# A change to a kernel

A Trainium2 kernel in raw Bass. Each change is traced through the code before it is run; then its result is given, and at the end why.

## The inputs

From the reference program:

~~~python
D_MODEL = 1024
BATCH = 1
SEQ = 512
DEPTH = 2
CHUNK = 64
Q_BLOCK = 128
D_FF = 2816
EPS = 1e-6
ROPE_BASE = 10000.0
ROPE_DIM = 32
MLA_HEADS = 8
MLA_Q_RANK = 256
MLA_KV_RANK = 128
MLA_NOPE = 64
MLA_ROPE = ROPE_DIM
MLA_V = 64
GLA_HEADS = 4
GLA_DK = 32
GLA_DV = 64
GLA_GATE_RANK = 16
GLA_TAU = 16.0
RET_HEADS = 4
RET_DK = ROPE_DIM
RET_DV = 64
MLA_WIDTH = MLA_HEADS * MLA_V
GLA_WIDTH = GLA_HEADS * GLA_DV
RET_WIDTH = RET_HEADS * RET_DV
MIX_WIDTH = MLA_WIDTH + GLA_WIDTH + RET_WIDTH
IN_SPLITS = (
    MLA_Q_RANK, MLA_KV_RANK, MLA_ROPE,
    GLA_HEADS * GLA_DK, GLA_HEADS * GLA_DK, GLA_WIDTH,
    GLA_GATE_RANK, GLA_WIDTH,
    RET_HEADS * RET_DK, RET_HEADS * RET_DK, RET_WIDTH,
    RET_WIDTH,
)
D_IN = sum(IN_SPLITS)
kernel_name = "hybrid_mla_gla_retention_macaron"
_drawn_inputs = setup_inputs
def setup_inputs(seed: int = 0) -> dict:
    key = jax.random.key(seed)
    ks = jax.random.split(key, 24)
    f32 = jnp.float32
    nrm = lambda k, shape, fan_in: jax.random.normal(k, shape, f32) * (fan_in ** -0.5)
    gain = lambda k, n: 1.0 + 0.02 * jax.random.normal(k, (DEPTH, n), f32)
    x = jax.random.normal(ks[0], (BATCH, SEQ, D_MODEL), f32)
    offset = jax.random.randint(ks[1], (BATCH, 1), 0, SEQ, dtype=jnp.int32)
    positions = offset + jnp.arange(SEQ, dtype=jnp.int32)[None, :]
    return {
        "x": x,
        "positions": positions,
        "ffn1_pre_g": gain(ks[2], D_MODEL),
        "ffn1_post_g": gain(ks[3], D_MODEL),
        "ffn1_w_gate": nrm(ks[4], (DEPTH, D_MODEL, D_FF), D_MODEL),
        "ffn1_w_up": nrm(ks[5], (DEPTH, D_MODEL, D_FF), D_MODEL),
        "ffn1_w_down": nrm(ks[6], (DEPTH, D_FF, D_MODEL), D_FF),
        "mix_pre_g": gain(ks[7], D_MODEL),
        "mix_post_g": gain(ks[8], D_MODEL),
        "w_in": nrm(ks[9], (DEPTH, D_MODEL, D_IN), D_MODEL),
        "mla_q_norm_g": gain(ks[10], MLA_Q_RANK),
        "mla_w_q_up": nrm(ks[11], (DEPTH, MLA_Q_RANK, MLA_HEADS * (MLA_NOPE + MLA_ROPE)), MLA_Q_RANK),
        "mla_kv_norm_g": gain(ks[12], MLA_KV_RANK),
        "mla_w_kv_up": nrm(ks[13], (DEPTH, MLA_KV_RANK, MLA_HEADS * (MLA_NOPE + MLA_V)), MLA_KV_RANK),
        "gla_w_gate_up": nrm(ks[14], (DEPTH, GLA_GATE_RANK, GLA_HEADS * GLA_DK), GLA_GATE_RANK),
        "gla_b_gate": 0.1 * jax.random.normal(ks[15], (DEPTH, GLA_HEADS * GLA_DK), f32),
        "gla_norm_g": gain(ks[16], GLA_DV),
        "ret_norm_g": gain(ks[17], RET_DV),
        "w_out": nrm(ks[18], (DEPTH, MIX_WIDTH, D_MODEL), MIX_WIDTH),
        "ffn2_pre_g": gain(ks[19], D_MODEL),
        "ffn2_post_g": gain(ks[20], D_MODEL),
        "ffn2_w_gate": nrm(ks[21], (DEPTH, D_MODEL, D_FF), D_MODEL),
        "ffn2_w_up": nrm(ks[22], (DEPTH, D_MODEL, D_FF), D_MODEL),
        "ffn2_w_down": nrm(ks[23], (DEPTH, D_FF, D_MODEL), D_FF),
    }
def setup_inputs(seed=0):
    import zlib
    import numpy as np
    out = dict(_drawn_inputs(seed))
    spreads = {}
    factors = {'mla_q_norm_g': 8.0,
     'mla_kv_norm_g': 7.035,
     'gla_norm_g': 14.664,
     'ret_norm_g': 15.744,
     'ffn2_pre_g': 3.818,
     'ffn2_post_g': 5.538}
    for name, (base, spread) in spreads.items():
        noise = np.random.default_rng([zlib.crc32(name.encode()), seed]).standard_normal(out[name].shape)
        drawn = base * np.exp(spread * noise) if base else spread * noise
        out[name] = __import__('jax').numpy.asarray(drawn.astype(out[name].dtype))
    for name, factor in factors.items():
        out[name] = (out[name] * factor).astype(out[name].dtype)
    return out
~~~

## The kernel

This version passes the check below. Parts that the changes do not touch are left out, as marked.

~~~python
from contextlib import ExitStack
import concourse.bass as bass
from concourse import mybir
ALU = mybir.AluOpType
ACT = mybir.ActivationFunctionType
F32 = mybir.dt.float32
F32R = mybir.dt.float32r
I32 = mybir.dt.int32
AX_X = mybir.AxisListType.X
P = 128
SEQ = 512
D = 1024
DT = D // P
DEPTH = 2
FF = 2816
FT = FF // P
CHUNK = 64
NCHUNK = SEQ // CHUNK
BLK = SEQ // P
EPS = 1e-6
TAU = 16.0
HEADS = 8
NOPE, ROPE, DV = 64, 32, 64
QK = NOPE + ROPE
QR, KVR = 256, 128
GH, DK = 4, 32
GV = GH * DV
GATE_RANK = 16
MASKED = -3.0e38
FFN_PAIRS = FT + FT // 2
IN_PAIRS, OUT_PAIRS = 8, 4
MIX_PAIRS = IN_PAIRS + OUT_PAIRS
PAIRS = 2 * FFN_PAIRS + MIX_PAIRS
SLAB = 8 * P
SQUARES = 2 * DT - 1
NORMS = 8
G_PRE = (0, 16, 32)
G_POST = (8, 24, 40)
G_Q, G_KV, G_GLA, G_RET = 48, 50, 51, 52
GAINS = 53
C_ID = 0
C_TRI = C_ID + P
C_ROT = C_TRI + P
C_DEC = C_ROT + P
C_LOW = C_DEC + GH * P
C_QDEC = C_LOW + CHUNK
C_KDEC = C_QDEC + CHUNK
C_CDEC = C_KDEC + CHUNK
C_SIGN = C_CDEC + 1
C_TWICE = C_SIGN + 1
C_HSEL = C_TWICE + 64
C_INV = C_HSEL + 2
CONSTS = C_INV + 1
X_ORDER = [0, 1, 2, 3, 4, 5, 6, 7]
F_ORDER = [4, 5, 6, 7, 0, 1, 2, 3]
TWO_PI = 6.283185307179586
C1 = 6.28125
C2 = 0.0019350051879882812
C3 = TWO_PI - C1 - C2
ROUND = 12582912.0
QK_BANK, LIN_BANKS, OUT_BANK = 0, (1, 6), 7
RING = (2, 3, 4, 5)
STEPS = HEADS * BLK
AHEAD = 3
LIN_STEP = 3
NORM_STEP = LIN_STEP + 3 * BLK
GATE_STEP = NORM_STEP + 5
DVE_STEPS = 123
ACT_STEPS = 2
def hybrid_trunk(nc, x_in, positions, stream, gains_in, w_q_up, w_kv_up, w_gate_up, b_gate, consts, out):
    ctx = ExitStack()
    with ctx:
        def sb(name, shape, dt=F32, stack=ctx):
            return stack.enter_context(nc.sbuf_tensor(name, shape, dt))
        per_layer, ahead = {}, {}
        def sem(name, times, before=0):
            made = ctx.enter_context(nc.semaphore(name))
            per_layer[made], ahead[made] = times, before
            return made
        def counter(layer):
            def due(semaphore, n):
                return layer * per_layer[semaphore] + n + ahead[semaphore]
            return due
        ps = ctx.enter_context(nc.psum_tensor("ps", [P, 8, 512], F32))
# ... lines 85 to 91 left out
        xH = sb("xH", [P, DT, SEQ], F32R)
        xL = sb("xL", [P, DT, SEQ], F32R)
        raw = sb("raw", [P, 2, 2 * SLAB])
        WH = sb("WH", [P, 2, 2 * SLAB], F32R)
        WL = sb("WL", [P, 2, 2 * SLAB], F32R)
        rstd_x = sb("rstd_x", [P, SEQ])
        f_last = sb("f_last", [P, SEQ])
        gate3 = sb("gate3", [P, SEQ])
        gate = sb("gate", [P, SEQ])
        up = sb("up", [P, SEQ])
        xg = [gate, up]
        sq = sb("sq", [P, 2, SEQ])
        acc = sb("acc", [P, SEQ])
        ident = sb("ident", [P, P])
        ones = sb("ones", [P, 1])
# ... lines 107 to 118 left out
        share = sb("share", [P, 4])
# ... lines 120 to 122 left out
        mq = sb("mq", [P, 2, SEQ])
        ckv = sb("ckv", [P, SEQ])
        krgg = sb("krgg", [P, SEQ])
        heads = sb("heads", [P, 4, SEQ])
        gq, gk, rq, rk = (heads[:, t, :] for t in range(4))
        v_tok = sb("v_tok", [P, BLK, 2 * GV])
        gates = [gate, up, f_last, gate3]
        cos = sb("cos", [P, SEQ])
        sin = sb("sin", [P, SEQ])
        wq = sb("wq", [P, 2, HEADS * P])
        wkv = sb("wkv", [P, HEADS * (NOPE + DV)])
        wgu = sb("wgu", [P, GH * DK])
        bias = sb("bias", [P, GH * DK])
# ... lines 136 to 163 left out
        wH_ready = sem("wH_ready", PAIRS)
        wL_ready = sem("wL_ready", PAIRS)
        pair_done = sem("pair_done", PAIRS, 2)
# ... lines 167 to 170 left out
        x_ready = sem("x_ready", 3 * DT, DT)
        gains_ready = sem("gains_ready", 1, 1)
        first_gains_ready = sem("first_gains_ready", 1, 1)
        xH_ready = sem("xH_ready", 3 * DT)
        xL0_ready = sem("xL0_ready", 3)
        xL_ready = sem("xL_ready", 3 * (DT - 1))
        sq_ready = sem("sq_ready", 6 * DT)
        sq_used = sem("sq_used", 3 * SQUARES)
        f_last_kept = sem("f_last_kept", 3)
        f_ready = sem("f_ready", 3 * (DT - 1))
        f_normed = sem("f_normed", 3 * DT)
        col_ready = sem("col_ready", NORMS)
        mean_ready = sem("mean_ready", NORMS)
        rstd_ready = sem("rstd_ready", NORMS)
        spread_ready = sem("spread_ready", NORMS)
        o_spread = sem("o_spread", 3)
        spread_kept = sem("spread_kept", 3)
# ... lines 188 to 192 left out
        dve_step = sem("dve_step", DVE_STEPS)
# ... lines 194 to 234 left out
        gatedL_ready = sem("gatedL_ready", 4)
        headsH_ready = sem("headsH_ready", HEADS // 2)
        headsL_ready = sem("headsL_ready", HEADS // 2)
# ... lines 238 to 255 left out
        def _(sp):
            sp.dma_start(raw[:, 0, :], stream[0]).then_inc(landed[0], 16)
            sp.dma_start(gains_all[:], gains_in.rearrange("l p g -> p l g")).then_inc(gains_landed, 16)
            for c in range(4):
                sp.dma_start(x[:, 2 * c:2 * c + 2, :], x_in[:, 2 * c:2 * c + 2, :]).then_inc(x_landed[c], 16)
            sp.dma_start(raw[:, 1, :], stream[1]).then_inc(landed[1], 16)
            sp.dma_start(ident[:], consts[:, C_ID:C_ID + P]).then_inc(ident_landed, 16)
            for c in range(4):
                sp.wait_ge(x_landed[c], 16)
                sp.sem_inc(x_ready, 2)
            with sp.Fori(1, DEPTH * PAIRS // 2) as m:
                for slot in range(2):
                    sp.wait_ge(wH_ready, 2 * m + (slot - 1))
                    sp.wait_ge(wL_ready, 2 * m + (slot - 1))
                    sp.dma_start(raw[:, slot, :], stream[2 * m + slot]).then_inc(landed[slot], 16)
            sp.wait_ge(wH_ready, DEPTH * PAIRS - 1)
            sp.wait_ge(wL_ready, DEPTH * PAIRS - 1)
            sp.dma_start(raw[:, 0, :], stream[0]).then_inc(landed[0], 16)
            for n, k in enumerate(X_ORDER):
                sp.wait_ge(x_ready, ahead[x_ready] + DEPTH * per_layer[x_ready] - DT + n + 1)
                sp.dma_start(out[:, k, :], x[:, k, :]).then_inc(out_stored, 16)
            sp.wait_ge(out_stored, 16 * DT)
        @block.tensor
        def _(pe):
            mm = nc.tensor.matmul
            pe.sem_inc(pair_done, 2)
            pe.wait_ge(start_ready, 1)
            pe.wait_ge(ident_landed, 16)
            def three(dst, wh, wl, xh, xl, start, stop):
                mm(dst, wh, xh, start=start, stop=False)
                mm(dst, wh, xl, start=False, stop=False)
                return mm(dst, wl, xh, start=False, stop=stop)
            with pe.Fori(0, DEPTH) as layer:
                due = counter(layer)
                def first_pair(p, slot, banks, stage):
                    pe.wait_ge(wH_ready, due(wH_ready, p + 1))
                    pe.wait_ge(wL_ready, due(wL_ready, p + 1))
                    for n, k in enumerate(X_ORDER):
                        pe.wait_ge(xH_ready, due(xH_ready, DT * stage + n + 1))
                        for j in range(2):
                            at = j * SLAB + k * P
                            mm(ps[:, banks[j], :], WH[:, slot, at:at + P], xH[:, k, :], start=n == 0, stop=False)
                            mm(ps[:, banks[j], :], WL[:, slot, at:at + P], xH[:, k, :], start=False, stop=False)
                        if n == 0:
                            pe.wait_ge(xL0_ready, due(xL0_ready, stage + 1))
                        else:
                            pe.wait_ge(xL_ready, due(xL_ready, (DT - 1) * stage + n))
                        for j in range(2):
                            at = j * SLAB + k * P
                            last = mm(ps[:, banks[j], :], WH[:, slot, at:at + P], xL[:, k, :],
                                      start=False, stop=n == DT - 1)
                    last.then_inc(pair_done, 1)
                def tiles_pair(p, slot, banks, widths=(P, P), spread_norm=None):
                    pe.wait_ge(wH_ready, due(wH_ready, p + 1))
                    pe.wait_ge(wL_ready, due(wL_ready, p + 1))
                    for n, k in enumerate(X_ORDER):
                        if n == DT // 2 and spread_norm is not None:
                            spread(spread_norm, 6)
                        for j in range(2):
                            at = j * SLAB + k * P
                            last = three(ps[0:widths[j], banks[j], :], WH[:, slot, at:at + widths[j]],
                                         WL[:, slot, at:at + widths[j]], xH[:, k, :], xL[:, k, :],
                                         n == 0, n == DT - 1)
                    last.then_inc(pair_done, 1)
                def columns(bank, squares):
                    pe.wait_ge(sq_used, due(sq_used, squares))
                    for c in range(BLK):
                        last = mm(ps[:, bank, c:c + 1], acc[:, c * P:(c + 1) * P], ones[:], start=True, stop=True)
                    last.then_inc(col_ready, 1)
                def spread(norm, bank):
                    pe.wait_ge(rstd_ready, due(rstd_ready, norm + 1))
                    for c in range(BLK):
                        last = mm(ps[:, bank, c * P:(c + 1) * P], rstd[:, c:c + 1].broadcast_to([P, P]), ident[:],
                                  start=True, stop=True)
                    last.then_inc(spread_ready, 1)
                def down_pair(p, slot, moving, first, last_pair, scaled=None):
                    pe.wait_ge(wH_ready, due(wH_ready, p + 1))
                    pe.wait_ge(wL_ready, due(wL_ready, p + 1))
                    for d in F_ORDER:
                        if scaled is not None and d == 0:
                            pe.wait_ge(gu_scaled, due(gu_scaled, scaled))
                        for j in range(2):
                            at = j * SLAB + d * P
                            h, l = moving[j]
                            last = three(ps[:, d, :], WH[:, slot, at:at + P], WL[:, slot, at:at + P], h, l,
                                         first and j == 0, last_pair and j == 1)
                        if last_pair and d != F_ORDER[-1]:
                            last.then_inc(f_ready, 1)
                    last.then_inc(pair_done, 1)
                def ffn(stage, f_stage, base, norm):
                    slot = base % 2
                    first_pair(base, slot, (0, 7), stage)
                    tiles_pair(base + 1, 1 - slot, (2, 3))
                    columns(6, SQUARES * stage + DT)
                    tiles_pair(base + 2, slot, (4, 5), spread_norm=norm)
                    with pe.Fori(1, FT // 2 - 1) as i:
                        for j in range(2):
                            pe.wait_ge(gu_scaled, due(gu_scaled, FT * f_stage + 2 * i + j))
                            tiles_pair(base + 2 * i + 1 + j, (slot + 1 + j) % 2, (2 * j, 2 * j + 1))
                    pe.wait_ge(gu_scaled, due(gu_scaled, FT * (f_stage + 1) - 2))
                    tiles_pair(base + FT - 1, 1 - slot, (0, 1))
                    pe.wait_ge(spread_kept, due(spread_kept, stage + 1))
                    def hidden(j, f):
                        pe.wait_ge(hH_ready, due(hH_ready, FT * f_stage + f + 2))
                        pe.wait_ge(hL_ready, due(hL_ready, FT * f_stage + f + 2))
                        return [(hH[:, f + a, :], hL[:, f + a, :]) for a in range(2)]
                    for j in range(2):
                        down_pair(base + FT + j, (slot + j) % 2, hidden(j, 2 * j), j == 0, False,
                                  scaled=FT * (f_stage + 1) if j == 0 else None)
                    with pe.Fori(1, FT // 4) as m:
                        for j in range(2):
                            down_pair(base + FT + 2 * m + j, (slot + j) % 2, hidden(j, 4 * m + 2 * j), False, False)
                    down_pair(base + FT + FT // 2 - 1, slot, hidden(0, FT - 2), False, True)
                    after(stage, norm + 1)
                def after(stage, norm):
                    pe.wait_ge(f_last_kept, due(f_last_kept, stage + 1))
                    pe.wait_ge(sq_used, due(sq_used, SQUARES * (stage + 1)))
                    for c in range(BLK):
                        mm(ps[:, 7, c:c + 1], acc[:, c * P:(c + 1) * P], ones[:], start=c == 0, stop=False,
                           skip_group_check=True)
                    pe.wait_ge(sq_ready, due(sq_ready, 2 * DT * (stage + 1)))
                    for c in range(BLK):
                        last = mm(ps[:, 7, c:c + 1], sq[:, 1, c * P:(c + 1) * P], ones[:], start=False, stop=True,
                                  skip_group_check=True)
                    last.then_inc(col_ready, 1)
                    spread(norm, 7)
                def mixer(base, norm):
                    stage = 1
                    slot = base % 2
                    def pair(i, banks, **kw):
                        tiles_pair(base + i, (slot + i) % 2, banks, **kw)
                    def values_pair(i, banks):
                        s = (slot + i) % 2
                        pe.wait_ge(wH_ready, due(wH_ready, base + i + 1))
                        pe.wait_ge(wL_ready, due(wL_ready, base + i + 1))
                        for b in range(BLK):
                            dst = ps[:, banks[b // 2], (b % 2) * GV:(b % 2 + 1) * GV]
                            for k in range(DT):
                                at, tok = k * GV, slice(b * P, (b + 1) * P)
                                mm(dst, xH[:, k, tok], WH[:, s, at:at + GV], start=k == 0, stop=False)
                                mm(dst, xH[:, k, tok], WL[:, s, at:at + GV], start=False, stop=False)
                                last = mm(dst, xL[:, k, tok], WH[:, s, at:at + GV], start=False, stop=k == DT - 1)
                        last.then_inc(pair_done, 1)
                    first_pair(base, slot, (0, 7), stage)
                    pair(1, (2, 3), widths=(P, QK + GATE_RANK))
                    columns(6, SQUARES * stage + DT)
                    pair(2, (4, 5), spread_norm=norm)
                    pe.wait_ge(in_kept, due(in_kept, 2))
                    pair(3, (0, 1))
                    pe.wait_ge(in_kept, due(in_kept, 4))
# ... lines 406 to 450 left out
                    def make_values(b):
                        mm(ps[:, RING[b], :], ckv[:, b * P:(b + 1) * P],
                           wkv[:].rearrange("p (h c) -> p h c", h=HEADS)[:, :, NOPE:NOPE + DV],
                           start=True, stop=True).then_inc(vm_psum, 1)
# ... lines 455 to 510 left out
                    def linear_squares(t):
                        pe.wait_ge(o_sq, due(o_sq, t + 1))
                        for c in range(BLK):
                            last = mm(ps[:, LIN_BANKS[0], t * 8 + 2 * c:t * 8 + 2 * c + 2], sq[:, t % 2, c * P:(c + 1) * P],
                                      head_sel, start=True, stop=True)
                        last.then_inc(o_sq_used if t < 3 else col_ready, 1)
                    def linear_spread(t):
                        if t == 0:
# ... lines 519 to 521 left out
                        for c in range(BLK):
                            for h in range(2):
                                at = t * 8 + 2 * c + h
                                last = mm(ps[h * DV:(h + 1) * DV, LIN_BANKS[t % 2], c * P:(c + 1) * P],
                                          rstd[:, at:at + 1].broadcast_to([P, DV]), ident[:], start=True, stop=True)
                        last.then_inc(o_spread if t < 3 else spread_ready, 1)
                    def linear(n):
                        if n < LIN_STEP:
                            state_parts(n + 1)
                        elif n < NORM_STEP:
                            b = (n - LIN_STEP) // 3
                            (gated_scores, retention_scores, linear_values)[(n - LIN_STEP) % 3](b)
                        elif NORM_STEP < n <= NORM_STEP + 2:
                            for t in range(2):
                                linear_squares(2 * (n - NORM_STEP - 1) + t)
                        elif GATE_STEP <= n < GATE_STEP + 4:
                            linear_spread(n - GATE_STEP)
                    def scores(m):
                        h, b = divmod(m, BLK)
                        if b == 0:
                            pe.wait_ge(q_ready, due(q_ready, h + 1))
                            pe.wait_ge(k_kept, due(k_kept, h + 1))
                        if m < BLK:
                            pe.wait_ge(vm_kept, due(vm_kept, m + 1))
                        mm(ps[:, RING[m % 4], 0:(b + 1) * P], qT[:, h % 2, b * P:(b + 1) * P],
                           kT[:, h % 2, 0:(b + 1) * P], start=True, stop=True).then_inc(scored, 1)
# ... lines 548 to 553 left out
                    def values(m):
                        h, b = divmod(m, BLK)
                        pe.wait_ge(turn_kept, due(turn_kept, m + 1))
                        if b == 0 and h % 2 == 0 and h:
                            pe.wait_ge(headsL_ready, due(headsL_ready, h // 2))
                        rows = slice(DV * (h % 2), DV * (h % 2 + 1))
                        for kk in range(b + 1):
                            last = mm(ps[rows, OUT_BANK, b * P:(b + 1) * P], v_mla[:, kk, h * DV:(h + 1) * DV],
                                      probT[:, m % 2, kk * P:(kk + 1) * P], start=kk == 0, stop=kk == b)
                        last.then_inc(valued, 1)
                    pe.wait_ge(in_kept, due(in_kept, 12))
                    for b in range(BLK):
                        make_values(b)
                    make_q(0)
                    pe.wait_ge(kpe_ready, due(kpe_ready, 1))
                    mm(ps[NOPE:P, LIN_BANKS[0], :], twice[NOPE:QK, :], krgg[NOPE:QK, :], start=True,
                       stop=True).then_inc(kpe_psum, 1)
# ... lines 571 to 584 left out
                            make_q(h + 2)
                        if h + 2 < HEADS and b == 2:
                            make_k(h + 2)
                        linear(n)
                        if n + AHEAD < STEPS:
                            scores(n + AHEAD)
                    values(STEPS - 1)
                    pe.wait_ge(gatedL_ready, due(gatedL_ready, 4))
                    pe.wait_ge(headsL_ready, due(headsL_ready, HEADS // 2))
                    for i in range(OUT_PAIRS):
                        down_pair(base + IN_PAIRS + i, (slot + i) % 2,
                                  [(xH[:, 2 * i + a, :], xL[:, 2 * i + a, :]) for a in range(2)],
                                  i == 0, i == OUT_PAIRS - 1)
                    after(stage, norm + 3)
                ffn(0, 0, 0, 0)
                mixer(FFN_PAIRS, 2)
                ffn(2, 1, FFN_PAIRS + MIX_PAIRS, 6)
        @block.scalar
        def _(act):
            af = nc.scalar.activation
            steps = [0]
            act.wait_ge(landed[0], 16)
            af(WH[:, 0, :], raw[:, 0, :], ACT.Copy).then_inc(wH_ready, 1)
            with act.Fori(0, DEPTH) as layer:
                due = counter(layer)
                steps[0] = 0
                def link(instruction):
                    steps[0] += 1
                    instruction.then_inc(act_step, 1)
                    act.wait_ge(act_step, due(act_step, steps[0]))
                def high(p, m, slot):
                    act.wait_ge(landed[slot], due(landed[slot], 16 * (m + 1)))
                    act.wait_ge(pair_done, due(pair_done, p - 1))
                    af(WH[:, slot, :], raw[:, slot, :], ACT.Copy).then_inc(wH_ready, 1)
                def high_at(p):
                    high(p, p // 2, p % 2)
                def split_x(stage, p):
                    for n, k in enumerate(X_ORDER):
                        act.wait_ge(x_ready, due(x_ready, DT * stage + n + 1 - DT))
                        g = first_gains[:, k:k + 1] if stage == 0 else gains[:, G_PRE[stage] + k:G_PRE[stage] + k + 1]
                        last = af(xH[:, k, :], x[:, k, :], ACT.Copy, scale=g)
# ... lines 626 to 631 left out
                    for n, k in enumerate(X_ORDER):
                        square(n, SQUARES * stage, x[:, k, :])
                def square(n, used, src):
                    if n >= 2:
                        act.wait_ge(sq_used, due(sq_used, used + n - 1))
                    af(sq[:, n % 2, :], src, ACT.Square).then_inc(sq_ready, 1)
                def keep_spread(stage, norm):
                    act.wait_ge(spread_ready, due(spread_ready, norm + 1))
                    af(rstd_x[:], ps[:, 6, :], ACT.Copy).then_inc(spread_kept, 1)
                def hidden(n, f):
                    act.wait_ge(gu_scaled, due(gu_scaled, n + 1))
                    af(gate[:], gate[:], ACT.Silu).then_inc(silu_ready, 1)
                    act.wait_ge(h_ready, due(h_ready, n + 1))
                    af(hH[:, f, :], up[:], ACT.Copy).then_inc(hH_ready, 1)
                def after(stage, p):
                    for n, d in enumerate(F_ORDER):
                        if n < DT - 1:
                            act.wait_ge(f_ready, due(f_ready, (DT - 1) * stage + n + 1))
                        else:
                            act.wait_ge(pair_done, due(pair_done, p + 1))
                        square(n, SQUARES * stage + DT, ps[:, d, :])
                def ffn(stage, f_stage, base, norm):
                    n0 = FT * f_stage
                    if stage == 0:
                        act.wait_ge(first_gains_ready, due(first_gains_ready, 0))
                    split_x(stage, base + 1)
                    high_at(base + 2)
                    high_at(base + 3)
                    keep_spread(stage, norm)
                    hidden(n0, 0)
                    hidden(n0 + 1, 1)
                    high_at(base + 4)
                    hidden(n0 + 2, 2)
                    with act.Fori(1, FT // 2 - 1) as i:
                        for j in range(2):
                            f = 2 * i + 1 + j
                            high(base + 2 + f, (base + 3 + j) // 2 + i, (base + 3 + j) % 2)
                            hidden(n0 + f, f)
                    high_at(base + FT + 1)
                    hidden(n0 + FT - 1, FT - 1)
                    with act.Fori(1, FT // 4) as m:
                        for j in range(2):
                            high(base + FT + 2 * m + j, (base + FT + j) // 2 + m, (base + FT + j) % 2)
                    high_at(base + FT + FT // 2 - 1)
                    high_at(base + FT + FT // 2)
                    after(stage, base + FFN_PAIRS - 1)
# ... lines 678 to 736 left out
                    def keep_k(h):
                        act.wait_ge(k_psum, due(k_psum, h + 1))
                        af(kT[0:NOPE, h % 2, :], ps[0:NOPE, QK_BANK, :], ACT.Copy).then_inc(k_kept, 1)
# ... lines 740 to 753 left out
                    def keep_heads(i):
                        act.wait_ge(valued, due(valued, 2 * BLK * (i + 1)))
                        af(xH[:, i, :], ps[:, OUT_BANK, :], ACT.Copy).then_inc(headsH_ready, 1)
# ... lines 757 to 818 left out
        def _(dve):
# ... lines 820 to 822 left out
            nc.vector.memset(ones_row[:], 1.0)
            nc.vector.memset(minus_half[:], -0.5).then_inc(start_ready, 1)
            dve.wait_ge(gains_landed, 16)
            nc.vector.tensor_copy(first_gains[:], gains_all[:, 0, G_PRE[0]:G_PRE[0] + DT]).then_inc(first_gains_ready, 1)
            nc.vector.tensor_copy(gains[:], gains_all[:, 0, :]).then_inc(gains_ready, 1)
            dve.wait_ge(wH_ready, 1)
            tt(WL[:, 0, :], raw[:, 0, :], WH[:, 0, :].bitcast(F32), ALU.subtract).then_inc(wL_ready, 1)
            dve.wait_ge(first_gains_ready, 1)
            dve.wait_ge(gains_ready, 1)
            with dve.Fori(0, DEPTH) as layer:
                due = counter(layer)
                steps[0] = 0
                def link(instruction):
                    steps[0] += 1
                    instruction.then_inc(dve_step, 1)
                    dve.wait_ge(dve_step, due(dve_step, steps[0]))
                def lows(p, slot):
                    dve.wait_ge(wH_ready, due(wH_ready, p + 1))
                    tt(WL[:, slot, :], raw[:, slot, :], WH[:, slot, :].bitcast(F32), ALU.subtract).then_inc(wL_ready, 1)
                def low_at(p):
                    lows(p, p % 2)
                def add_square(n, ready, used):
                    dve.wait_ge(sq_ready, due(sq_ready, ready + n + 1))
                    if n:
                        dve.wait_ge(sq_used, due(sq_used, used + n))
                        tt(acc[:], acc[:], sq[:, n % 2, :], ALU.add).then_inc(sq_used, 1)
                    else:
                        nc.vector.tensor_copy(acc[:], sq[:, 0, :]).then_inc(sq_used, 1)
                def mean_of(norm, bank, scale, eps):
                    dve.wait_ge(col_ready, due(col_ready, norm + 1))
                    ts(mean[:, 0:BLK], ps[:, bank, 0:BLK], scale, eps, ALU.mult, ALU.add).then_inc(mean_ready, 1)
                def low_first(stage):
                    dve.wait_ge(xH_ready, due(xH_ready, DT * stage + 1))
                    g = first_gains[:, 0:1] if stage == 0 else gains[:, G_PRE[stage]:G_PRE[stage] + 1]
                    stt(xL[:, 0, :], x[:, 0, :], g, xH[:, 0, :].bitcast(F32), ALU.mult,
                        ALU.subtract).then_inc(xL0_ready, 1)
                def hidden(n, f, banks, first=False):
                    if not first:
                        dve.wait_ge(hL_ready, due(hL_ready, n))
                    for j, dst in enumerate((gate, up)):
                        last = tt(dst[:], ps[:, banks[j], :], rstd_x[:], ALU.mult)
                    last.then_inc(gu_scaled, 1)
                    dve.wait_ge(silu_ready, due(silu_ready, n + 1))
                    tt(up[:], gate[:], up[:], ALU.mult).then_inc(h_ready, 1)
                    dve.wait_ge(hH_ready, due(hH_ready, n + 1))
                    tt(hL[:, f, :], up[:], hH[:, f, :].bitcast(F32), ALU.subtract).then_inc(hL_ready, 1)
                def after(stage, norm, share):
                    for n in range(DT - 1):
                        add_square(n, 2 * DT * stage + DT, SQUARES * stage + DT)
                        if F_ORDER[n] == 7:
                            nc.vector.tensor_copy(f_last[:], ps[:, 7, :]).then_inc(f_last_kept, 1)
                    mean_of(norm, 7, 1.0 / (D * share * share), EPS / (share * share))
                    dve.wait_ge(spread_ready, due(spread_ready, norm + 1))
                    link(nc.vector.tensor_copy(gate3[:], ps[:, 7, :]))
                    normed = (acc, sq[:, 0, :])
                    def to_residual(n):
                        k = X_ORDER[n]
                        g = G_POST[stage] + k
                        dve.wait_ge(f_normed, due(f_normed, DT * stage + n + 1))
                        stt(x[:, k, :], normed[n % 2][:], gains[:, g:g + 1], x[:, k, :], ALU.mult,
                            ALU.add).then_inc(x_ready, 1)
                    for n, k in enumerate(X_ORDER):
                        src = f_last[:] if k == 7 else ps[:, k, :]
                        if n >= 2:
                            dve.wait_ge(x_ready, due(x_ready, DT * stage + n - 1))
                        tt(normed[n % 2][:], src, gate3[:], ALU.mult).then_inc(f_normed, 1)
                        if n >= 1:
                            to_residual(n - 1)
                        if n == 2 and stage < 2:
                            low_first(stage + 1)
                    to_residual(DT - 1)
                    dve.wait_ge(x_ready, due(x_ready, DT * (stage + 1)))
                def ffn(stage, f_stage, base, norm):
                    n0 = FT * f_stage
                    if stage == 0:
                        low_first(0)
                    low_at(base + 1)
                    for n in range(DT):
                        add_square(n, 2 * DT * stage, SQUARES * stage)
                    low_at(base + 2)
                    mean_of(norm, 6, 1.0 / D, EPS)
                    low_at(base + 3)
                    dve.wait_ge(spread_kept, due(spread_kept, stage + 1))
                    hidden(n0, 0, (0, 7), first=True)
                    hidden(n0 + 1, 1, (2, 3))
                    low_at(base + 4)
                    dve.wait_ge(pair_done, due(pair_done, base + 3))
                    hidden(n0 + 2, 2, (4, 5))
                    with dve.Fori(1, FT // 2 - 1) as i:
                        for j in range(2):
                            f = 2 * i + 1 + j
                            lows(base + 2 + f, (base + 3 + j) % 2)
                            dve.wait_ge(pair_done, due(pair_done, base + f + 1))
                            hidden(n0 + f, f, (2 * j, 2 * j + 1))
                    dve.wait_ge(pair_done, due(pair_done, base + FT))
                    hidden(n0 + FT - 1, FT - 1, (0, 1))
                    low_at(base + FT + 1)
                    with dve.Fori(1, FT // 4) as m:
                        for j in range(2):
                            lows(base + FT + 2 * m + j, (base + FT + j) % 2)
                    low_at(base + FT + FT // 2 - 1)
                    low_at(base + FT + FT // 2)
                    after(stage, norm + 1, 0.5)
                def mixer(base, norm):
# ... lines 927 to 931 left out
                    low_at(base + 3)
                    def keep(bank, dst, r0=0, r1=P):
                        tt(dst[r0:r1], ps[r0:r1, bank, :], rstd_x[r0:r1, :], ALU.mult).then_inc(in_kept, 1)
                    dve.wait_ge(spread_kept, due(spread_kept, 2))
                    nc.vector.tensor_copy(rx_col[:], rstd[:, 0:BLK])
                    dve.wait_ge(pair_done, due(pair_done, base + 1))
                    keep(0, mq[:, 0, :])
                    keep(7, mq[:, 1, :])
                    dve.wait_ge(pair_done, due(pair_done, base + 2))
                    keep(2, ckv)
                    keep(3, krgg, NOPE, QK + GATE_RANK)
                    dve.wait_ge(mix_landed, due(mix_landed, 16 * 7))
                    link(nc.vector.tensor_copy(sin[:], cos[:].bitcast(I32)))
                    link(ts(sin[:], sin[:], inv_freq, None, ALU.mult))
# ... lines 946 to 949 left out
                    ts(sin[:], sin[:], 3.1415925, -3.1415925, ALU.min, ALU.max).then_inc(angle_ready, 1)
                    dve.wait_ge(pair_done, due(pair_done, base + 3))
                    keep(4, gq)
                    keep(5, gk)
# ... lines 954 to 956 left out
                    ts(cos[:], cos[:], -2.0, 1.0, ALU.mult, ALU.add).then_inc(rope_ready, 1)
                    dve.wait_ge(pair_done, due(pair_done, base + 4))
                    keep(0, rq)
                    keep(1, rk)
                    low_at(base + 5)
                    dve.wait_ge(col_ready, due(col_ready, norm + 2))
                    ts(mean[:, 0:BLK], ps[:, 6, 0:BLK], 1.0 / QR, EPS, ALU.mult, ALU.add)
                    ts(mean[:, BLK:2 * BLK], ps[:, 6, BLK:2 * BLK], 1.0 / KVR, EPS, ALU.mult, ALU.add).then_inc(mean_ready, 1)
                    dve.wait_ge(z_ready, due(z_ready, 1))
                    dve.wait_ge(soft_ready, due(soft_ready, 1))
                    stt(zg[:], ps[:, 7, :], 0.0, kf[:], ALU.min, ALU.subtract).then_inc(log_ready, 1)
                    low_at(base + 6)
                    dve.wait_ge(cum_ready, due(cum_ready, 1))
                    nc.vector.tensor_copy(b_last[:], ps[:, 7, CHUNK - 1::CHUNK]).then_inc(b_last_ready, 1)
                    low_at(base + 7)
                    dve.wait_ge(spread_ready, due(spread_ready, norm + 2))
# ... lines 973 to 976 left out
                    dve.wait_ge(exp_ready, due(exp_ready, 3))
                    tt(kf[:], gk[:], enb[:], ALU.mult).then_inc(k_ready, 1)
                    tt(kb[:], gk[:], eb[:], ALU.mult).then_inc(k_ready, 1)
                    tt(zg[:], zg[:], gk[:], ALU.mult).then_inc(k_ready, 1)
                    def turn(i, t, bank, r0, r1):
                        dve.wait_ge(rot_ready, due(rot_ready, i + 1))
# ... lines 983 to 985 left out
                        return tt(t[r0:r1, :], t[r0:r1, :], tmp, ALU.add)
                    dve.wait_ge(pair_done, due(pair_done, base + 7))
                    keep(0, gates[0])
                    keep(1, gates[1])
# ... lines 990 to 1062 left out
                    def linear(n):
                        if 1 <= n < LIN_STEP:
                            queries(n - 1)
                        if n < LIN_STEP:
                            add_states(n + 1)
                        elif n < NORM_STEP:
                            b, part = divmod(n - LIN_STEP, 3)
                            if part == 0:
                                if 2 <= b + 1 < BLK and b >= 1:
                                    queries(b + 1)
                                keep_low(b)
                            elif part == 1:
                                decayed(b)
                        elif n == NORM_STEP + 2:
                            dve.wait_ge(col_ready, due(col_ready, norm + 3))
                            ts(mean[:], ps[:, LIN_BANKS[0], 0:32], 1.0 / DV, EPS, ALU.mult, ALU.add).then_inc(mean_ready, 1)
                            low_at(base + IN_PAIRS)
                        if GATE_STEP <= n < GATE_STEP + 4:
                            gated_output(n - GATE_STEP)
                        if GATE_STEP + 2 <= n < GATE_STEP + 6:
                            t = n - GATE_STEP - 2
                            dve.wait_ge(gatedH_ready, due(gatedH_ready, t + 1))
                            tt(xL[:, 4 + t, :], heads[:, t, :], xH[:, 4 + t, :].bitcast(F32), ALU.subtract).then_inc(gatedL_ready, 1)
                        if n == GATE_STEP + 6:
                            low_at(base + IN_PAIRS + 1)
# ... lines 1088 to 1182 left out
    def tiles(w):
        return w.reshape(DT, P, w.shape[1]).transpose(1, 0, 2).reshape(P, -1)
    def rows(w):
        return w.reshape(-1, 2, P, D).transpose(0, 2, 1, 3).reshape(-1, P, 2 * SLAB)
    blocks = []
    for l in range(DEPTH):
        def ffn(name):
            wg, wu, wd = (inputs[f"{name}_w_{k}"][l] for k in ("gate", "up", "down"))
            for f in range(FT):
                c = slice(f * P, (f + 1) * P)
                blocks.append(np.concatenate([tiles(wg[:, c]), tiles(wu[:, c])], 1)[None])
            blocks.append(rows(wd))
        ffn("ffn1")
        w = inputs["w_in"][l]
        at = np.cumsum([0, 256, 128, 32, 128, 128, 256, 16, 256, 128, 128, 256, 256])
        mq, mkv, mkr, gq, gk, gv, gg, gr, rq, rk, rv, rg = (int(a) for a in at[:-1])
# ... lines 1199 to 1248 left out
def kernel(**inputs):
# ... lines 1250 to 1254 left out
    args = {k: nc.dram_tensor(k, v.shape, mybir.dt.from_np(v.dtype), kind="ExternalInput").ap()
            for k, v in arrays.items()}
    out = nc.dram_tensor("out", (P, DT, SEQ), F32, kind="ExternalOutput").ap()
# ... lines 1258 to 1262 left out
~~~

## The check

Each version is built for the chip and then run in the instruction-level simulator with its race detector on. The run must end, and the outputs must be finite and agree with the reference within bounds. A version can fail by a data race, a semaphore race, a deadlock, NaN or inf, wrong values, a read of memory that it has not written, or a refusal by the build. The simulator fills memory that was never written with NaN and refuses most reads of bytes that still belong to an earlier tile.

## Change 1, to the kernel above

~~~diff
--- before.py
+++ after.py
@@ -52,7 +52,9 @@
 C_INV = C_HSEL + 2
 CONSTS = C_INV + 1
 X_ORDER = [0, 1, 2, 3, 4, 5, 6, 7]
-F_ORDER = [4, 5, 6, 7, 0, 1, 2, 3]
+F_ORDER = [0, 1, 2, 3, 4, 5, 6, 7]
+FFN_START = [4, 5, 6, 7, 0, 1, 2, 3]
+MIX_START, MIX_REST = [0, 1, 6], [2, 3, 4, 5, 7]
 TWO_PI = 6.283185307179586
 C1 = 6.28125
 C2 = 0.0019350051879882812
@@ -95,7 +97,7 @@
         WH = sb("WH", [P, 2, 2 * SLAB], F32R)
         WL = sb("WL", [P, 2, 2 * SLAB], F32R)
         rstd_x = sb("rstd_x", [P, SEQ])
-        f_last = sb("f_last", [P, SEQ])
+        f_first = sb("f_first", [P, SEQ])
         gate3 = sb("gate3", [P, SEQ])
         gate = sb("gate", [P, SEQ])
         up = sb("up", [P, SEQ])
@@ -126,7 +128,7 @@
         heads = sb("heads", [P, 4, SEQ])
         gq, gk, rq, rk = (heads[:, t, :] for t in range(4))
         v_tok = sb("v_tok", [P, BLK, 2 * GV])
-        gates = [gate, up, f_last, gate3]
+        gates = [gate, up, f_first, gate3]
         cos = sb("cos", [P, SEQ])
         sin = sb("sin", [P, SEQ])
         wq = sb("wq", [P, 2, HEADS * P])
@@ -176,7 +178,7 @@
         xL_ready = sem("xL_ready", 3 * (DT - 1))
         sq_ready = sem("sq_ready", 6 * DT)
         sq_used = sem("sq_used", 3 * SQUARES)
-        f_last_kept = sem("f_last_kept", 3)
+        f_first_kept = sem("f_first_kept", 3)
         f_ready = sem("f_ready", 3 * (DT - 1))
         f_normed = sem("f_normed", 3 * DT)
         col_ready = sem("col_ready", NORMS)
@@ -328,23 +330,26 @@
                         last = mm(ps[:, bank, c * P:(c + 1) * P], rstd[:, c:c + 1].broadcast_to([P, P]), ident[:],
                                   start=True, stop=True)
                     last.then_inc(spread_ready, 1)
-                def down_pair(p, slot, moving, first, last_pair, scaled=None):
+                def down_tile(p, slot, d, moving, first, last_pair):
+                    for j in range(2):
+                        at = j * SLAB + d * P
+                        h, l = moving[j]
+                        last = three(ps[:, d, :], WH[:, slot, at:at + P], WL[:, slot, at:at + P], h, l,
+                                     first and j == 0, last_pair and j == 1)
+                    if last_pair and d != F_ORDER[-1]:
+                        last.then_inc(f_ready, 1)
+                    return last
+                def down_pair(p, slot, moving, first, last_pair, order=F_ORDER, scaled=None):
                     pe.wait_ge(wH_ready, due(wH_ready, p + 1))
                     pe.wait_ge(wL_ready, due(wL_ready, p + 1))
-                    for d in F_ORDER:
+                    for d in order:
                         if scaled is not None and d == 0:
                             pe.wait_ge(gu_scaled, due(gu_scaled, scaled))
-                        for j in range(2):
-                            at = j * SLAB + d * P
-                            h, l = moving[j]
-                            last = three(ps[:, d, :], WH[:, slot, at:at + P], WL[:, slot, at:at + P], h, l,
-                                         first and j == 0, last_pair and j == 1)
-                        if last_pair and d != F_ORDER[-1]:
-                            last.then_inc(f_ready, 1)
+                        last = down_tile(p, slot, d, moving, first, last_pair)
                     last.then_inc(pair_done, 1)
                 def ffn(stage, f_stage, base, norm):
                     slot = base % 2
-                    first_pair(base, slot, (0, 7), stage)
+                    first_pair(base, slot, (0, 1), stage)
                     tiles_pair(base + 1, 1 - slot, (2, 3))
                     columns(6, SQUARES * stage + DT)
                     tiles_pair(base + 2, slot, (4, 5), spread_norm=norm)
@@ -361,6 +366,7 @@
                         return [(hH[:, f + a, :], hL[:, f + a, :]) for a in range(2)]
                     for j in range(2):
                         down_pair(base + FT + j, (slot + j) % 2, hidden(j, 2 * j), j == 0, False,
+                                  order=FFN_START if j == 0 else F_ORDER,
                                   scaled=FT * (f_stage + 1) if j == 0 else None)
                     with pe.Fori(1, FT // 4) as m:
                         for j in range(2):
@@ -368,17 +374,17 @@
                     down_pair(base + FT + FT // 2 - 1, slot, hidden(0, FT - 2), False, True)
                     after(stage, norm + 1)
                 def after(stage, norm):
-                    pe.wait_ge(f_last_kept, due(f_last_kept, stage + 1))
+                    pe.wait_ge(f_first_kept, due(f_first_kept, stage + 1))
                     pe.wait_ge(sq_used, due(sq_used, SQUARES * (stage + 1)))
                     for c in range(BLK):
-                        mm(ps[:, 7, c:c + 1], acc[:, c * P:(c + 1) * P], ones[:], start=c == 0, stop=False,
+                        mm(ps[:, 0, c:c + 1], acc[:, c * P:(c + 1) * P], ones[:], start=c == 0, stop=False,
                            skip_group_check=True)
                     pe.wait_ge(sq_ready, due(sq_ready, 2 * DT * (stage + 1)))
                     for c in range(BLK):
-                        last = mm(ps[:, 7, c:c + 1], sq[:, 1, c * P:(c + 1) * P], ones[:], start=False, stop=True,
+                        last = mm(ps[:, 0, c:c + 1], sq[:, 1, c * P:(c + 1) * P], ones[:], start=False, stop=True,
                                   skip_group_check=True)
                     last.then_inc(col_ready, 1)
-                    spread(norm, 7)
+                    spread(norm, 0)
                 def mixer(base, norm):
                     stage = 1
                     slot = base % 2
@@ -396,7 +402,7 @@
                                 mm(dst, xH[:, k, tok], WL[:, s, at:at + GV], start=False, stop=False)
                                 last = mm(dst, xL[:, k, tok], WH[:, s, at:at + GV], start=False, stop=k == DT - 1)
                         last.then_inc(pair_done, 1)
-                    first_pair(base, slot, (0, 7), stage)
+                    first_pair(base, slot, (0, 1), stage)
                     pair(1, (2, 3), widths=(P, QK + GATE_RANK))
                     columns(6, SQUARES * stage + DT)
                     pair(2, (4, 5), spread_norm=norm)
@@ -561,6 +567,8 @@
                             last = mm(ps[rows, OUT_BANK, b * P:(b + 1) * P], v_mla[:, kk, h * DV:(h + 1) * DV],
                                       probT[:, m % 2, kk * P:(kk + 1) * P], start=kk == 0, stop=kk == b)
                         last.then_inc(valued, 1)
+                    def mixed(i):
+                        return [(xH[:, 2 * i + a, :], xL[:, 2 * i + a, :]) for a in range(2)]
                     pe.wait_ge(in_kept, due(in_kept, 12))
                     for b in range(BLK):
                         make_values(b)
@@ -588,13 +596,21 @@
                         linear(n)
                         if n + AHEAD < STEPS:
                             scores(n + AHEAD)
+                        else:
+                            if n + AHEAD == STEPS:
+                                pe.wait_ge(gatedL_ready, due(gatedL_ready, 4))
+                                pe.wait_ge(headsL_ready, due(headsL_ready, 1))
+                                pe.wait_ge(wH_ready, due(wH_ready, base + IN_PAIRS + 1))
+                                pe.wait_ge(wL_ready, due(wL_ready, base + IN_PAIRS + 1))
+                            down_tile(base + IN_PAIRS, slot, MIX_START[n + AHEAD - STEPS], mixed(0), True, False)
                     values(STEPS - 1)
-                    pe.wait_ge(gatedL_ready, due(gatedL_ready, 4))
-                    pe.wait_ge(headsL_ready, due(headsL_ready, HEADS // 2))
-                    for i in range(OUT_PAIRS):
-                        down_pair(base + IN_PAIRS + i, (slot + i) % 2,
-                                  [(xH[:, 2 * i + a, :], xL[:, 2 * i + a, :]) for a in range(2)],
-                                  i == 0, i == OUT_PAIRS - 1)
+                    for d in MIX_REST:
+                        if d == OUT_BANK:
+                            pe.wait_ge(headsL_ready, due(headsL_ready, HEADS // 2))
+                        last = down_tile(base + IN_PAIRS, slot, d, mixed(0), True, False)
+                    last.then_inc(pair_done, 1)
+                    for i in range(1, OUT_PAIRS):
+                        down_pair(base + IN_PAIRS + i, (slot + i) % 2, mixed(i), False, i == OUT_PAIRS - 1)
                     after(stage, norm + 3)
                 ffn(0, 0, 0, 0)
                 mixer(FFN_PAIRS, 2)
@@ -869,27 +885,32 @@
                 def after(stage, norm, share):
                     for n in range(DT - 1):
                         add_square(n, 2 * DT * stage + DT, SQUARES * stage + DT)
-                        if F_ORDER[n] == 7:
-                            nc.vector.tensor_copy(f_last[:], ps[:, 7, :]).then_inc(f_last_kept, 1)
-                    mean_of(norm, 7, 1.0 / (D * share * share), EPS / (share * share))
+                        if n == 0:
+                            nc.vector.tensor_copy(f_first[:], ps[:, 0, :]).then_inc(f_first_kept, 1)
+                    mean_of(norm, 0, 1.0 / (D * share * share), EPS / (share * share))
                     dve.wait_ge(spread_ready, due(spread_ready, norm + 1))
-                    link(nc.vector.tensor_copy(gate3[:], ps[:, 7, :]))
                     normed = (acc, sq[:, 0, :])
+                    def norm_tile(n):
+                        k = X_ORDER[n]
+                        a, b = (f_first[:], ps[:, 0, :]) if k == 0 else (ps[:, k, :], gate3[:])
+                        if n >= 2:
+                            dve.wait_ge(x_ready, due(x_ready, DT * stage + n - 1))
+                        tt(normed[n % 2][:], a, b, ALU.mult).then_inc(f_normed, 1)
                     def to_residual(n):
                         k = X_ORDER[n]
                         g = G_POST[stage] + k
                         dve.wait_ge(f_normed, due(f_normed, DT * stage + n + 1))
                         stt(x[:, k, :], normed[n % 2][:], gains[:, g:g + 1], x[:, k, :], ALU.mult,
                             ALU.add).then_inc(x_ready, 1)
-                    for n, k in enumerate(X_ORDER):
-                        src = f_last[:] if k == 7 else ps[:, k, :]
+                    norm_tile(0)
+                    to_residual(0)
+                    link(nc.vector.tensor_copy(gate3[:], ps[:, 0, :]))
+                    for n in range(1, DT):
+                        norm_tile(n)
+                        if n == 1 and stage < 2:
+                            low_first(stage + 1)
                         if n >= 2:
-                            dve.wait_ge(x_ready, due(x_ready, DT * stage + n - 1))
-                        tt(normed[n % 2][:], src, gate3[:], ALU.mult).then_inc(f_normed, 1)
-                        if n >= 1:
                             to_residual(n - 1)
-                        if n == 2 and stage < 2:
-                            low_first(stage + 1)
                     to_residual(DT - 1)
                     dve.wait_ge(x_ready, due(x_ready, DT * (stage + 1)))
                 def ffn(stage, f_stage, base, norm):
@@ -903,7 +924,7 @@
                     mean_of(norm, 6, 1.0 / D, EPS)
                     low_at(base + 3)
                     dve.wait_ge(spread_kept, due(spread_kept, stage + 1))
-                    hidden(n0, 0, (0, 7), first=True)
+                    hidden(n0, 0, (0, 1), first=True)
                     hidden(n0 + 1, 1, (2, 3))
                     low_at(base + 4)
                     dve.wait_ge(pair_done, due(pair_done, base + 3))
@@ -936,7 +957,7 @@
                     nc.vector.tensor_copy(rx_col[:], rstd[:, 0:BLK])
                     dve.wait_ge(pair_done, due(pair_done, base + 1))
                     keep(0, mq[:, 0, :])
-                    keep(7, mq[:, 1, :])
+                    keep(1, mq[:, 1, :])
                     dve.wait_ge(pair_done, due(pair_done, base + 2))
                     keep(2, ckv)
                     keep(3, krgg, NOPE, QK + GATE_RANK)
~~~

### Trace

1. The diff, hunk by hunk.
   - `F_ORDER` becomes 0..7. `FFN_START`, `MIX_START` and `MIX_REST` are new.
   - Buffer `f_last` and semaphore `f_last_kept` are renamed `f_first` and `f_first_kept`. The shapes and the count of 3 are unchanged, and the `gates` alias follows.
   - PE `down_pair` is split into `down_tile` and `down_pair` with an `order` argument.
   - PE `first_pair` in `ffn` and in `mixer` writes banks (0, 1) in place of (0, 7).
   - PE `after` uses bank 0 for the column sums and the spread.
   - PE mixer: tiles 0, 1 and 6 of the first output pair move into the attention tail (n = 29, 30, 31). The rest run after `values(STEPS - 1)`.
   - DVE `after` keeps bank 0 early. Tile 0 is normalised and added to the residual before `gate3` is copied, and `low_first` moves after `norm_tile(1)`.
   - DVE `hidden(n0, 0, ...)` and `keep(...)` read bank 1 in place of bank 7.

2. `F_ORDER` and `f_ready`. With `d != F_ORDER[-1]`, tiles 0..6 increment `f_ready` (7 = DT - 1) and tile 7 raises `pair_done`. ACT runs through the same order, waiting on `f_ready` for n = 0..6 and on `pair_done` for n = 7. The counts agree.

3. `f_first`. DVE at n = 0 passes `add_square(0)`, so ACT has read bank 0 and square 0 is ready. It then copies `ps[:, 0, :]` to `f_first` and increments `f_first_kept` once per stage, three per layer. PE `after` waits `f_first_kept` at stage + 1 before its column matmuls overwrite bank 0. ACT's read of bank 0 is covered too: `sq_ready` for that tile precedes the copy. Could the columns clobber data still wanted? No, because the tile is in `f_first`.

4. The columns and spread in bank 0. The four start/accumulate matmuls keep the old pattern: start at c = 0 clears the bank's bits, and later columns overwrite. `mean_of(norm, 0, ...)` waits `col_ready`. The spread waits `rstd_ready`, which lies behind `mean_ready` in unprinted GpSimd lines, the same chain that bank 7 had. `spread_ready` then releases DVE.

5. FFN interior. `first_pair` fills banks 0 and 1, and `hidden(n0, 0, (0, 1))` reads them.
   - The next write of (0, 1) is loop i = 1, j = 0, which waits `gu_scaled` at 2 and so follows hidden 0.
   - j = 1 writes (2, 3) after `gu_scaled` 3, past hidden 1.
   - The last gate/up pair, f = 21, uses (0, 1). The down pair starts at 4, 5, 6, 7 and waits `gu_scaled` 22 before d = 0, so banks 0 and 1 are free by then, and 2 and 3 also.
   - Bank 6 is guarded by `spread_kept`, and 4 and 5 by earlier `gu_scaled` counts.
   - Bank 7 is no longer written by `first_pair`.

6. Mixer front. `keep(0, ...)` and `keep(1, ...)` raise `in_kept` to 2. PE waits `in_kept` 2 before `pair(3, (0, 1))`, so both banks have been read. This place is clean.

7. Early output tiles. At n = 29 PE waits `gatedL_ready` 4, `headsL_ready` 1, and `wH_ready` and `wL_ready` for the pair. `mixed(0)` reads `xH` tiles 0 and 1, which are head pairs 0 and 1. Does a count of 1 cover tile 1? The printed `values(m)` at m = 24 (h = 6, b = 0) waits `headsL_ready` 3. It is issued on PE before n = 29 if the unprinted loop calls values about one step behind, so tile 1 is then final. Banks 1 and 6 hold linear work, whose final readers are in left-out `gated_output` ahead of `gatedL_ready`. Bank 0's last q/k readers lie some steps back and precede the scores through `q_ready` and `k_kept`. Bank 7 is written only after `headsL_ready` 4. Nothing printed breaks here, though part of the chain is unseen.

8. `first_pair` of the next stage against DVE `after`. What holds PE back?
   - `wH_ready` and `wL_ready` for the pair: for the mixer, base = 33 and its low half is `low_at(base + FT + FT // 2)`, issued by DVE before its `after`. That wait is long met.
   - `xH_ready` at DT * stage + n + 1, so at n = 0 a single increment of the stage.
   - At n = 0 PE then issues, for j = 0 and 1, `WH` and `WL` matmuls into `ps[:, 0, :]` and `ps[:, 1, :]` with start=True, before it reaches the wait on `xL0_ready`.

9. The release of `xH_ready` 1. ACT `split_x` waits `x_ready` for tile n = 0 only and then writes `xH[:, 0, :]`. The increment is in left-out lines. It must be able to follow from x tile 0 alone: the new DVE `low_first(stage + 1)` waits for it at n = 1, when DVE has raised only one `x_ready` of that stage.

10. DVE order in the new `after`.
    - `norm_tile(0)` reads bank 0.
    - `to_residual(0)` raises `x_ready`.
    - `link(nc.vector.tensor_copy(gate3[:], ps[:, 0, :]))` reads bank 0.
    - `norm_tile(1)` reads `ps[:, 1, :]`, the only copy of output tile 1.
    - `low_first` waits on `xH_ready`.

    Once `to_residual(0)` increments, the path `x_ready` → ACT → `xH_ready` → PE is open, while the copy from bank 0 and the read of bank 1 come later on DVE.

11. Does anything order those reads before PE's writes? `f_normed` is waited on only by DVE in the printed code. `dve_step` from the link is waited on by DVE. `xL0_ready` comes after `norm_tile(1)`, but PE waits on it only after the WH and WL matmuls of n = 0. PE's previous block ends with its own spread, so queue order covers PE against itself only. In the old code `gate3` was copied and linked first, `norm` of tile 1 preceded `to_residual(0)`, and banks 0 and 7 held nothing still wanted when `x_ready` rose.

12. Timing for the first transition, layer 0 from ffn1 to the mixer. A 512-column VectorE read of PSUM costs about 120 + 512 cycles at 0.96 GHz, about 0.66 µs, and two such instructions follow the increment. One ScalarE copy takes about 0.6 µs. PE's writes therefore land around the copy and the bank 1 read. The Trainium skill's PSUM page says that TensorE writing a bank and quadrant while VectorE reads it is a collision that hardware does not arbitrate. Even without overlap in time, no wait orders the two.

13. Weighing. The unordered pairs are the PE write of bank 1 against `norm_tile(1)`, and the PE write of bank 0 against the `gate3` copy. They arise at the first stage boundary and at each later one. A left-out ACT wait on `f_normed` could in principle close bank 1, but nothing printed suggests one. Wrong values could follow from the same fault, but the race comes first. The forecast is a data race on PSUM.

Verdict before the run: it fails with a data race (chance of passing: 6 in 100).

### Result

The version failed with a data race.

~~~text
PsumBankConflict: PSUM bank conflict (core 0): PE WRITE(ps) and the earlier DVE READ(ps) both use PSUM bank 0, partitions 0-31, and nothing orders them: the earlier instruction is DVE instruction #149 and engine PE is only synchronized with DVE instructions through #148.
Prior Instruction I-4749 : DVE TensorCopy out=[dt.float32@gate3_set:[[512, 128], [1, 512]]] in=[dt.float32@ps_set:[[4096, 128], [1, 512]]]  update:S[dve_step]++1
Current Instruction I-907 :  PE Matmult wait:S[xH_ready]>=R[PE_tmp_904] out=[dt.float32@ps_set:[[4096, 128], [1, 512]]] in=[dt.float32r@xH_set:[[4096, 128], [1, 512]], dt.float32r@WH_set+2048:[[4096, 128], [1, 128]]] start_tensor_calc=True stop_tensor_calc=False tile_size=(128, 128) tile_position=(0, 0) 
~~~

## Trying a fix

Steps 10 and 11: the DVE read of bank 0, #149, is the `gate3` copy; PE, released through `xH_ready`, is ordered only through #148, likely `to_residual(0)`. Raising `x_ready` after that copy and `norm_tile(1)` also closes the same gap on bank 1.

~~~diff
--- before.py
+++ after.py
@@ -904,12 +904,12 @@
                             ALU.add).then_inc(x_ready, 1)
                     norm_tile(0)
+                    link(nc.vector.tensor_copy(gate3[:], ps[:, 0, :]))
+                    norm_tile(1)
                     to_residual(0)
-                    link(nc.vector.tensor_copy(gate3[:], ps[:, 0, :]))
-                    for n in range(1, DT):
+                    if stage < 2:
+                        low_first(stage + 1)
+                    for n in range(2, DT):
                         norm_tile(n)
-                        if n == 1 and stage < 2:
-                            low_first(stage + 1)
-                        if n >= 2:
-                            to_residual(n - 1)
+                        to_residual(n - 1)
                     to_residual(DT - 1)
                     dve.wait_ge(x_ready, due(x_ready, DT * (stage + 1)))
~~~

Both bank reads now precede the first `x_ready` increment of the stage, so `xH_ready` carries them to PE; `hidden` already relies on a later DVE increment covering an earlier read. Counts of `x_ready`, `f_normed` and `dve_step` stay the same. `low_first` still follows `to_residual(0)`, so its wait can be met. The main risk is a second conflict in the early output tiles, whose guards rest partly on left-out lines. Chance of passing: 85 in 100.

The patched version passed the check.

The run confirms that the reordered DVE lines remove the conflict; the patched version was not run on a chip. It is a real cure: both bank reads now come before the `x_ready` increment that releases PE. It gives up the early increment, so ACT's split of tile 0 can no longer overlap the `gate3` copy or `norm_tile(1)`. The bank 1 part was not tested alone.

## Why change 1 failed

The Trainium skill's PSUM page gives the rule: TensorE writing and VectorE reading one bank and quadrant at once collide, unarbitrated. Before the change, `link` on the `gate3` copy stood ahead of the whole loop, so `x_ready` implied it. On the chip an overlap raises a collision error and can return wrong data, and even without overlap PE could overwrite the spread before `gate3` takes it; how often was not run.

The trace in hindsight. Steps 8 to 11 decided it. One detail of step 8 is false: only the `WH` matmul of each bank has start=True at n = 0, and the `WL` matmul has `start=False`. This does not change the argument, since both write the bank. The result settles the bank 0 pair and shows that the left-out ACT lines add no closing wait for it. Step 9 rested on the unprinted `xH_ready` increment, which the message's PE wait supports. The bank 1 pair of steps 11 and 13 is not named by the message; the patched version orders it too, but no run shows it alone. Step 13's "each later one" was not shown by the failing run, and the layer boundary also has `first_gains_ready`, whose later increments are not printed. Step 7 leaned on left-out loop lines; the patched version leaves its early tiles unchanged and passed.

To carry over. When an increment that releases the next stage is moved earlier, list every PSUM read still to come after it on that engine, and check which of those banks the released matmuls write and which wait orders each read before the write.
